# A change to a kernel

A Trainium2 kernel in raw Bass. Each change is traced through the code before it is run; then its result is given, and at the end why.

## The inputs

From the reference program:

~~~python
D_MODEL = 1024
BATCH = 1
SEQ = 4096
DEPTH = 1
DEC_BATCH = 1
DEC_SEQ = 32
PAST_LEN = 4096
CHUNK = 64
D_MIX = D_MODEL
D_A = D_MIX // 2
D_B = D_MIX - D_A
CONV_A = 3
CONV_B = 31
RMS_EPS = 1e-6
LN_EPS = 1e-5
D_IN = 4 * D_A + 3 * D_B
SPLITS = [D_A, 2 * D_A, 3 * D_A, 4 * D_A, 4 * D_A + D_B, 4 * D_A + 2 * D_B]
kernel_name = "hybrid_shortconv_conformerconv_stream_step"
_drawn_inputs = setup_inputs
def setup_inputs(seed: int = 0) -> dict:
    key = jax.random.key(seed)
    ks = jax.random.split(key, 14)
    f32 = jnp.float32
    return {
        "x_prompt": jax.random.normal(ks[0], (BATCH, SEQ, D_MODEL), f32),
        "x_sample": jax.random.normal(ks[1], (DEC_BATCH, DEC_SEQ, D_MODEL), f32),
        "state_conv_a": jax.random.normal(ks[2], (DEPTH, DEC_BATCH, CONV_A - 1, D_A), f32),
        "state_conv_b": 0.5 * jax.random.normal(ks[3], (DEPTH, DEC_BATCH, CONV_B - 1, D_B), f32),
        "norm_g": 1.0 + 0.02 * jax.random.normal(ks[4], (DEPTH, D_MODEL), f32),
        "w_in": jax.random.normal(ks[5], (DEPTH, D_MODEL, D_IN), f32) * D_MODEL ** -0.5,
        "conv_a_w": jax.random.normal(ks[6], (DEPTH, CONV_A, D_A), f32) * CONV_A ** -0.5,
        "conv_b_w": jax.random.normal(ks[7], (DEPTH, CONV_B, D_B), f32) * CONV_B ** -0.5,
        "conv_b_bias": 0.02 * jax.random.normal(ks[8], (DEPTH, D_B), f32),
        "ln_b_g": 1.0 + 0.02 * jax.random.normal(ks[9], (DEPTH, D_B), f32),
        "ln_b_b": 0.02 * jax.random.normal(ks[10], (DEPTH, D_B), f32),
        "w_out": jax.random.normal(ks[11], (DEPTH, D_MIX, D_MODEL), f32) * D_MIX ** -0.5,
        "final_norm_g": 1.0 + 0.02 * jax.random.normal(ks[12], (D_MODEL,), f32),
    }
def setup_inputs(seed=0):
    import zlib
    import numpy as np
    out = dict(_drawn_inputs(seed))
    spreads = {}
    factors = {'conv_b_bias': 6.37, 'ln_b_g': 8.0, 'ln_b_b': 8.0, 'final_norm_g': 2.888}
    for name, (base, spread) in spreads.items():
        noise = np.random.default_rng([zlib.crc32(name.encode()), seed]).standard_normal(out[name].shape)
        drawn = base * np.exp(spread * noise) if base else spread * noise
        out[name] = __import__('jax').numpy.asarray(drawn.astype(out[name].dtype))
    for name, factor in factors.items():
        out[name] = (out[name] * factor).astype(out[name].dtype)
    return out
~~~

## The kernel

This version passes the check below. Parts that the changes do not touch are left out, as marked.

~~~python
import concourse.bass as bass
from concourse import mybir
from contextlib import ExitStack
F32 = mybir.dt.float32
F32R = mybir.dt.float32r
I32 = mybir.dt.int32
ALU = mybir.AluOpType
ACT = mybir.ActivationFunctionType
P = 128
D = 1024
KC = D // P
DA = 512
JT = DA // P
SEQ, SAMPLE = 4096, 32
KA, KB = 3, 31
HA, HB = KA - 1, KB - 1
# ... lines 17 to 19 left out
TB = 460
PAD = BLOCKS * TB - SEQ - SAMPLE
S0, P0 = PAD, PAD + SAMPLE
TOK = BLOCKS * TB
STAT_COLS = 4
STAT_ROWS = TB // STAT_COLS
HALF = KC // 2
HC = HALF * P
SECTION = {"h": 0, "b": 1, "c": 2, "z": 3, "a": 4, "g": 5, "zb": 6}
ORDER = [(k, j) for j in range(JT) for k in ("ga", "hc", "bz")] + [("zz", 0), ("zz", 1)]
G14 = len(ORDER)
UNITS = 5
PERIODS = UNITS * G14
III = 4 * G14
PRODUCTS = 7 * III
FIRST_LOADED = 7 * G14
def kind(n):
    return ORDER[n % G14][0]
def which(n):
    return ORDER[n % G14][1]
def unit(n):
    return n // G14
def weight_tiles(g):
    k, q = ORDER[g]
    if k == "zz":
        return SECTION["zb"] * JT + 2 * q, SECTION["zb"] * JT + 2 * q + 1
    return SECTION[k[1] if k == "bz" else ("g" if k == "ga" else "h")] * JT + q, \
        SECTION["b" if k == "bz" else ("a" if k == "ga" else "c")] * JT + q
P1, P5, P6, P3, P7, P2, P4 = range(7)
WEIGHT_OF = {P1: 0, P2: 1, P4: 3}
SUM_OF = {P5: 0, P6: 1, P3: 2, P7: 3}
S1, S2, S4, S3 = range(4)
SUM_ORDER = [S1, S2, S4, S3]
# ... lines 53 to 57 left out
FIRST_LO = [P1, P2, P5, P3, P6, P7, P4]
QA, QB, QD, QC = 0, 1, 2, 3
QUARTER = {"A": QA, "B": QB, "D": QD, "C": QC}
TILE_QUARTER = "ADBC"
# ... lines 62 to 68 stand in the diff
        return {"ga": ["v1s", "v1"], "hc": ["u1s", "u1"] + taps, "bz": ["b1s", "b1", "zs", "z"], "zz": []}[kind(n)]
    return {"ga": ["v1"], "hc": ["u1"] + taps, "bz": ["b1", "z"], "zz": []}[kind(n)]
def pool_ops(n):
    if unit(n) == 0:
# ... lines 73 to 77 left out
def numbered(ops):
    at, c = {}, 0
# ... lines 80 to 84 left out
ACT_AT, DVE_AT, POOL_AT = numbered(act_ops), numbered(dve_ops), numbered(pool_ops)
# ... lines 86 to 92 left out
def period_of(k, u, j):
    return u * G14 + ORDER.index((k, j))
JOBS = UNITS * JT
ACC_W = [SAMPLE + HB + 2 * TB - P0, 2 * TB, 2 * TB, 2 * TB, TB]
CA_W = [SAMPLE + HA + 2 * TB - P0, 2 * TB, 2 * TB, 2 * TB, TB]
VW, UW = 968, 928
VP, UP = HB + SAMPLE + HB, HA + SAMPLE + HA
BLK0 = TB - P0
def tap_quota(n):
# ... lines 102 to 105 left out
        return 7
    if g == G14 - 1 and u < 3:
# ... lines 108 to 114 stand in the diff
    for n in range(PERIODS):
        quota = tap_quota(n)
        before[n], after[n] = [], []
        for part, limit in ((before[n], min(4 if n >= III else 6, quota)), (after[n], quota)):
# ... lines 119 to 125 stand in the diff
                    end[job] = n
    return before, after, end, todo
TAPS_BEFORE, TAPS_AFTER, JOB_END, TAPS_LEFT = tap_plan()
def conv_sent(job):
    return 32 * (job + 1) if job < JT else 32 * JT + 16 * (job + 1 - JT)
# ... lines 131 to 136 left out
ACC_BANK, STAT_BANK = 6, 7
FIRST_BANK = [7, 6]
def build_program(nc, A):
    ctx = ExitStack()
    with ctx:
        def sb(name, shape, dt=F32, scope=ctx):
            return scope.enter_context(nc.sbuf_tensor(name, shape, dt))
# ... lines 144 to 147 left out
        def sem(name):
            return ctx.enter_context(nc.semaphore(name))
# ... lines 150 to 152 left out
        rstd_d = nc.dram_tensor("rstd_spill", [1, BLOCKS * P * STAT_COLS], F32).ap()
# ... lines 154 to 170 left out
        x_var = sb("x_mean_square_eps", [P, 2 * STAT_COLS])
        x_rs = sb("x_rstd_columns", [P, 2 * STAT_COLS])
        ssq = sb("row_mean_sq", [P, 2])
        mean_sq = sb("row_mean_sq_eps", [P, 2])
# ... lines 175 to 181 stand in the diff
        row = sb("x_row", [P, D], F32, early)
        spread = sb("rstd_spread", [P, TB + 4], F32, early)
        xf, xf_f32 = sb_two("xf", [P, 7, 2 * HALF, TB], early)
# ... lines 185 to 191 stand in the diff
        wo, wo_f32 = sb_two("w_out_split", [P, KC, 2, D])
        cb0 = sb("conv_b_0", [P, JT, OB])
# ... lines 194 to 203 left out
        ps = ctx.enter_context(nc.psum_tensor("ps", [P, 8, 512], F32))
# ... lines 205 to 207 left out
        first_squares = [xf_f32[:, P6, :, :], xf_f32[:, P7, :, :]]
        def first_stats(b):
# ... lines 210 to 223 stand in the diff
                flat = xf_flat_f32 if f32 else xf_flat
                return flat[:, at:at + 2 * HC].rearrange("p (l m) -> p l m", l=2)
            slot = unit0_slot(i) if unit(n) == 0 else slot_of(7 * n + i)
            return (ring_f32 if f32 else ring)[:, slot, :, :]
# ... lines 228 to 243 left out
        def slot_of(q):
            return (q + 5) % 9
        def weights_in(q):
            return 16 * ((q - FIRST_LOADED) // 9 + 1)
# ... lines 248 to 274 stand in the diff
        mean_w_ready = sem("mean_weights_ready")
        first_sq = sem("first_blocks_squared")
# ... lines 277 to 292 left out
        xf_sum = sem("x_form_sums")
        xf_hi = sem("x_form_hi")
# ... lines 295 to 301 stand in the diff
        w_lo_w = sem("w_lo_of_weights")
        w_lo_s = sem("w_lo_of_sums")
        sums_out = [[sem(f"w_sums_out_{h}_{s}") for s in range(2)] for h in range(2)]
# ... lines 305 to 310 left out
        half_done = sem("half_tile_done")
# ... lines 312 to 315 left out
        summed = sem("first_tile_summed")
# ... lines 317 to 319 left out
        pool_made = sem("made_by_pool")
        taps_done = sem("taps_done")
        spill_ab = [sem(f"spilled_ab_{s}") for s in range(2)]
        spill_dc = [sem(f"spilled_dc_{s}") for s in range(2)]
        conv_out = sem("conv_out")
        v_state = [sem(f"state_b_out_{s}") for s in range(2)]
# ... lines 326 to 356 left out
        def need(eng, s, value):
            if not (isinstance(value, int) and value <= 0):
                eng.wait_ge(s, value)
# ... lines 360 to 364 left out
        def wait_evacuated(eng, n, t):
            if kind(n) == "zz" or t == 0:
                eng.wait_ge(act_made, ACT_AT[n, TILE_QUARTER[t]])
            else:
                eng.wait_ge(dve_made, DVE_AT[n, F2[kind(n)] + "1"])
        def wait_second_block(eng, n):
            eng.wait_ge(pool_made, POOL_AT[n, F2[kind(n)] + "2"])
        def wait_a_free(eng, n):
# ... lines 373 to 377 left out
            else:
                eng.wait_ge(dve_made, DVE_AT[m, F2[kind(m)] + "1"])
# ... lines 380 to 392 left out
        def wait_c_free(eng, n):
            m = n - 2
            if m >= 0 and kind(m) != "zz":
                eng.wait_ge(pool_made, POOL_AT[m, F2[kind(m)] + "2"])
# ... lines 397 to 407 stand in the diff
                m = period_of("hc", (h - 1) // JT, (h - 1) % JT)
                eng.wait_ge(dve_made, DVE_AT[m, "t2"])
# ... lines 410 to 453 left out
        def _(sp):
# ... lines 455 to 459 left out
            def prompt_rows(b):
                at = BLK0 + TB * (b - 1)
# ... lines 462 to 473 left out
            def send_rstd(w, b):
                sp.wait_ge(x_rstd, stat_count(w, b) + 2)
                at = P * STAT_COLS * (2 * w + b)
                dst = rstd_d[0, at:at + TB].rearrange("(r c) -> r c", c=STAT_COLS)
                sp.dma_start(dst, x_rs[0:STAT_ROWS, STAT_COLS * b:STAT_COLS * (b + 1)]).then_inc(rstd_out, 16)
            def spread_rstd(w, b):
                sp.wait_ge(rstd_out, 16 * stat_count(w, b))
                need(sp, x_scaled, 8 * (stat_count(w, b) - 1))
                at = P * STAT_COLS * (2 * w + b)
                sp.dma_start(spread[:, 0:TB], rstd_d[:, at:at + TB].to_broadcast([P, TB])).then_inc(x_spread, 16)
            def prepare_x(n, early):
                w, g = unit(n) + 1, n % G14
                if w > 4:
                    return
# ... lines 488 to 510 stand in the diff
                a = unit0_slot(PRODUCT_OF_SUM[2 * h])
                sp.dma_start(dst[:, 2 * h:2 * h + 2], ring[:, a:a + 2, :, :].bitcast(F32)).then_inc(
                    sums_out[h][g % 2], 16)
            def load_chunk(g, c, slot):
                src = A["w_in"][weight_tiles(g)[c // 2]].rearrange("p (c m) -> p c m", c=2)[:, c % 2]
                sp.dma_start(ring_f32[:, slot, 1, :], src).then_inc(ring_in[slot], 16)
            def load_form(q):
                g, i, slot = q // 7 % G14, q % 7, slot_of(q)
                if q < FIRST_LOADED + 2:
                    sp.wait_ge(w_sum, 4 * G14)
                    sp.wait_ge(w_lo_w, 3 * G14)
# ... lines 522 to 531 left out
                    sp.dma_start(ring[:, slot, :, :].bitcast(F32), src[:, SUM_OF[i]]).then_inc(ring_in[slot], 16)
            def load_late(r):
# ... lines 534 to 540 stand in the diff
                blocks = 1 if uu == 4 else 2
                cols = slice(2 * TB * uu, 2 * TB * uu + blocks * TB)
                if kind(n) == "bz":
                    sp.wait_ge(dve_made, DVE_AT[n, "z"])
                    sp.dma_start(outa_d[P * q:P * (q + 1), cols].rearrange("p (b t) -> p b t", t=TB),
                                 sets[:, s, QA:QA + blocks, :]).then_inc(spill_ab[s], 16)
                if kind(n) == "zz":
                    sp.wait_ge(act_made, ACT_AT[n, "A" if uu == 4 else "B"])
                    sp.dma_start(zb_d[2 * P * q:2 * P * q + P, cols].rearrange("p (b t) -> p b t", t=TB),
                                 sets[:, s, QA:QA + blocks, :]).then_inc(spill_ab[s], 16)
                    sp.wait_ge(act_made, ACT_AT[n, "D" if uu == 4 else "C"])
                    sp.dma_start(zb_d[2 * P * q + P:2 * P * (q + 1), cols].rearrange("p (b t) -> p b t", t=TB),
                                 sets[:, s, QD:QD + blocks, :]).then_inc(spill_dc[s], 16)
                if uu in (0, 4) and kind(n) in ("ga", "hc"):
                    stream = "sample" if uu == 0 else "prompt"
                    rows = slice(P * q, P * (q + 1))
                    if kind(n) == "ga":
                        job, at = JT * uu + q, SAMPLE if uu == 0 else TB
                        sp.wait_ge(dve_made, DVE_AT[n, "v1s" if uu == 0 else "v1"])
                        sp.dma_start(A[f"new_b_{stream}"][rows, :],
                                     v[:, job % 2, at:at + HB]).then_inc(v_state[job % 2], 16)
                    else:
                        at = SAMPLE if uu == 0 else TB
                        sp.wait_ge(dve_made, DVE_AT[n, "u1s" if uu == 0 else "u1"])
                        sp.dma_start(A[f"new_a_{stream}"][rows, :], u[:, at:at + HA]).then_inc(u_state, 16)
# ... lines 566 to 578 stand in the diff
                        store_conv(job)
            def load_wo(e):
                if e == 0:
                    sp.wait_ge(product_done, PRODUCTS)
                need(sp, wo_hi, e - 1)
                sp.dma_start(wo_f32[:, e, 1, :], A["w_out"][P * e:P * (e + 1), :]).then_inc(wo_in[e % 2], 16)
            def load_first(dst, dram, L, j, arrived):
                src = dram[P * j:P * (j + 1), ln_cols(L):ln_cols(L) + OB]
                sp.dma_start(dst[:, j, :], src).then_inc(arrived, 16)
            def first_loads(g, half):
                j = 2 * (g % 2) + half
                if g == 2 and half == 0:
                    sp.wait_ge(x8_lo, 2)
                    sp.wait_ge(conv_out, conv_sent(7))
# ... lines 593 to 598 left out
                if g in (4, 5):
# ... lines 600 to 608 stand in the diff
                w = ln_width(L)
                src = conv_d.rearrange("(j p) t -> p j t", p=P)[:, :, bass.ds(ln_cols(L), w)]
                sp.dma_start(cb[s][:, :, 0:w], src).then_inc(cb_in[s], 16)
            def load_mix(L, s):
# ... lines 613 to 615 left out
                for at, dram, arrived in ((0, outa_d, oa_in), (JT, zb_d, zt_in)):
                    src = dram.rearrange("(j p) t -> p j t", p=P)[:, :, bass.ds(ln_cols(L), w)]
                    sp.dma_start(MIX_F32[s][:, 0, at:at + JT, 0:w], src).then_inc(arrived[s], 16)
            for x in range(2):
                src = A["xT"][0, :, x].rearrange("p (k t) -> p k t", t=TB)
                sp.dma_start(st[:, x, :, :], src).then_inc(st_in[x], 16)
            sp.dma_start(gain[:, :], A["norm_g"]).then_inc(gain_in, 16)
# ... lines 623 to 631 stand in the diff
            store_sums(0, 1)
            store_sums(1, 0)
            for n in range(1, G14):
# ... lines 635 to 641 stand in the diff
                store_sums(n, 1)
                store_convs(n)
                spill(n - 1)
                prepare_x(n, False)
# ... lines 646 to 650 left out
            for n in range(G14, III):
                for i in range(7):
# ... lines 653 to 663 left out
                    else:
                        load_late(q - PRODUCTS)
            for n in range(III, PERIODS):
                g = n - III
# ... lines 668 to 679 stand in the diff
                if isinstance(R, int) and R == SAMPLE_ROWS:
                    return A[f"{name}_sample"]
                return A[f"{name}_prompt"][bass.ds(P * R, P), :]
# ... lines 683 to 699 left out
            sp.wait_ge(half_done, 4 * G14)
            load_residual(0, 0, P)
            sp.wait_ge(dve_made, DVE_AT[period_of("hc", 4, JT - 1), "u1"])
            sp.wait_ge(spill_ab[0], ab_sent(PERIODS - 2))
            sp.wait_ge(spill_dc[0], dc_sent(PERIODS - 2))
            sp.dma_start(fgain[:, :], A["final_norm_g"].to_broadcast([P, D])).then_inc(fg_in, 16)
# ... lines 706 to 718 left out
        def _(pool):
# ... lines 720 to 746 left out
            def x_scale(w, e):
                pool.wait_ge(x_gain, 16 * (w - 1) + e + 1)
                pool.wait_ge(x_spread, 16 * stat_count(w, e // KC))
                part = st[:, e // HALF, e % HALF, :]
                pool.tensor_tensor(part, part, spread[:, 0:TB], ALU.mult).then_inc(x_scaled, 1)
# ... lines 752 to 757 left out
            def prepare_x(n):
                w, g = unit(n) + 1, n % G14
                if w > 4:
                    return
                if g in (6, 7) or (g in (10, 11) and w < 4):
                    e = {6: 0, 7: 4, 10: 8, 11: 12}[g]
                    for x in range(e, e + 4):
                        x_scale(w, x)
# ... lines 766 to 772 stand in the diff
                to = [weights(g, i, True)[:, 1, :] for i in PRODUCT_OF_SUM]
                w11, w12, w21, w22 = [raw_weights(g, c) for c in range(4)]
                a, b, op = {S1: (w21, w22, ALU.add), S2: (to[S1], w11, ALU.subtract),
                            S4: (w12, to[S2], ALU.subtract), S3: (w11, w21, ALU.subtract)}[x]
                pool.tensor_tensor(to[x], a, b, op).then_inc(w_sum, 1)
            def sum_low_half(g, x):
                pool.wait_ge(w_hi_s, 4 * g + x + 1)
                if x in (S1, S2):
                    pool.wait_ge(w_sum, 4 * g + x + 2)
# ... lines 782 to 789 left out
            def rings_low(n):
# ... lines 791 to 796 stand in the diff
                pool.wait_ge(late_hi, r + 1)
                slot = late_slot(r)
                pool.tensor_tensor(ring[:, slot, 1, :], ring_f32[:, slot, 1, :], ring[:, slot, 0, :].bitcast(F32),
                                   ALU.subtract).then_inc(late_lo, 1)
            def edges(n):
                uu, q = unit(n), which(n)
                job = JT * uu + q
                if kind(n) == "ga":
                    wait_v_free(pool, job)
                    to = v[:, job % 2, 0:HB]
                    if uu == 0:
                        pool.wait_ge(const_in, 112)
                        pool.tensor_copy(to, hist_b[:, q, :]).then_inc(pool_made, 1)
                        pool.memset(v[:, job % 2, HB + SAMPLE:VP], 0.0).then_inc(pool_made, 1)
                    else:
                        pool.wait_ge(pool_made, POOL_AT[n - G14, "carry"])
                        pool.tensor_copy(to, v_carry[:, q, :]).then_inc(pool_made, 1)
                if kind(n) == "hc":
                    wait_u_free(pool, n)
                    if uu == 0:
                        pool.tensor_copy(u[:, 0:HA], hist_a[:, q, :]).then_inc(pool_made, 1)
                        pool.memset(u[:, HA + SAMPLE:UP], 0.0).then_inc(pool_made, 1)
                    else:
                        pool.wait_ge(pool_made, POOL_AT[n - G14, "carry"])
                        pool.tensor_copy(u[:, 0:HA], u_carry[:, q, :]).then_inc(pool_made, 1)
            def second_block(n):
# ... lines 823 to 827 left out
                if kind(n) == "ga":
                    at = VP + BLK0 if uu == 0 else HB + TB
# ... lines 830 to 832 left out
                if kind(n) == "hc":
                    at = UP + BLK0 if uu == 0 else HA + TB
                    pool.wait_ge(summed, 2 * n + 2)
                    pool.tensor_tensor(u[:, at:at + TB], second, sets[:, s, QB, :], ALU.mult).then_inc(pool_made, 1)
                if kind(n) == "bz":
                    at = HA + SAMPLE + BLK0 if uu == 0 else TB
                    pool.wait_ge(dve_made, DVE_AT[period_of("hc", uu, q), "t2"])
                    pool.tensor_tensor(ca[:, at:at + TB], ca[:, at:at + TB], second, ALU.mult).then_inc(pool_made, 1)
            def carry(n):
# ... lines 842 to 845 left out
                if kind(n) == "ga":
                    at = VW - HB if uu == 0 else 2 * TB
                    pool.tensor_copy(v_carry[:, q, :], v[:, q % 2, at:at + HB]).then_inc(pool_made, 1)
                else:
                    at = UP + BLK0 + TB - HA if uu == 0 else 2 * TB
# ... lines 851 to 866 left out
            def sum_low(L):
                w = ln_width(L)
                pool.wait_ge(ln_sum_hi, L + 1)
                pool.tensor_tensor(ta_split[:, 0, 0:w], ta[:, 0, 0:w], ta_split[:, 1, 0:w].bitcast(F32),
                                   ALU.subtract).then_inc(ln_sum_lo, 1)
# ... lines 872 to 896 left out
            weight_sum(1, S3)
            sum_low_half(1, S4)
            sum_low_half(1, S3)
# ... lines 900 to 921 stand in the diff
                g = n - III
                if n == III:
                    last_quarter(n - 1)
# ... lines 925 to 941 stand in the diff
            def step(L, s):
                for r, (R, rs, rows) in enumerate(row_tiles(L)):
# ... lines 944 to 951 left out
        def _(act):
# ... lines 953 to 965 left out
            def times_gain(w, e):
# ... lines 967 to 969 left out
                part = st[:, x, e % HALF, :]
                act.activation(part, part, ACT.Copy, scale=gain[:, k:k + 1]).then_inc(x_gain, 1)
# ... lines 972 to 975 left out
            def gains(n):
                w, g = unit(n) + 1, n % G14
                if w <= 4 and 2 <= g < 2 + 4 * blocks_of(w):
                    times_gain(w, 2 * g - 4)
# ... lines 980 to 986 stand in the diff
                act.wait_ge(w_sum, 4 * g + x + 1)
                i = PRODUCT_OF_SUM[x]
                act.activation(weights(g, i)[:, 0, :], weights(g, i, True)[:, 1, :], ACT.Copy).then_inc(w_hi_s, 1)
            def ring_high(n, i):
                act.wait_ge(ring_in[slot_of(7 * n + i)], weights_in(7 * n + i))
                act.activation(weights(n, i)[:, 0, :], weights(n, i, True)[:, 1, :], ACT.Copy).then_inc(ring_hi, 1)
            def rings_high(n):
# ... lines 994 to 999 stand in the diff
                slot = late_slot(r)
                act.wait_ge(ring_in[slot], late_weights_in(r))
                act.activation(ring[:, slot, 0, :], ring_f32[:, slot, 1, :], ACT.Copy).then_inc(late_hi, 1)
# ... lines 1003 to 1010 left out
            def form_high(w, i):
                x_slot_free(act, w, i)
                src = {P1: (x_scaled, 16 * (w - 1) + 4, 0), P2: (x_scaled, 16 * (w - 1) + 8, 1),
                       P3: (x_scaled, 16 * w, 3), P5: (xf_sum, 4 * w - 3, None), P7: (xf_sum, 4 * w - 2, 2),
                       P6: (xf_sum, 4 * w - 1, 0), P4: (xf_sum, 4 * w, None)}[i]
                act.wait_ge(src[0], src[1])
                for h in range(2):
                    k = slice(2 * h, 2 * h + 2)
                    of = xf_f32[:, i, HALF + 2 * h:HALF + 2 * h + 2, :] if src[2] is None else st[:, src[2], k, :]
                    act.activation(xf[:, i, k, :], of, ACT.Copy).then_inc(xf_hi, 1)
            def x8_high(r):
                act.wait_ge(x_scaled, 48 + 4 * (r // 2) + 4)
                act.wait_ge(product_done, product(III - 1, P1))
                act.activation(xf[:, 0, 2 * r:2 * r + 2, :], st[:, r // 2, 2 * (r % 2):2 * (r % 2) + 2, :],
                               ACT.Copy).then_inc(x8_hi, 1)
            FUNC = {"ga": ACT.Sigmoid, "zz": ACT.Silu, "hc": ACT.Copy, "bz": ACT.Silu}
            def evacuate(n, t):
# ... lines 1028 to 1031 left out
                act.activation(sets[:, n % 2, QUARTER[TILE_QUARTER[t]], :], ps[:, bank_of(n, t), 0:TB],
                               FUNC[kind(n)]).then_inc(act_made, 1)
            def copy(n, i, quarter, copied):
                bank = set_banks(n)[0 if i == P5 else 2]
                act.wait_ge(product_done, product(n, i))
                if i == P1 and n < 2:
                    act.wait_ge(w_sum, 4)
                    act.wait_ge(w_lo_w, 3)
                act.activation(sets[:, n % 2, quarter, :], ps[:, bank, 0:TB], ACT.Copy).then_inc(copied, 1)
            def gate_in_place(n):
                if kind(n) == "hc":
                    return
                s = n % 2
                for x, name in enumerate(act_ops(n)):
                    q = sets[:, s, QUARTER[name], :]
                    if name in "AB":
                        act.wait_ge(summed, 2 * n + x + 1)
                        act.activation(q, q, FUNC[kind(n)]).then_inc(act_made, 1)
                    else:
                        act.wait_ge(c22_made, n + 1)
                        src = ps[:, set_banks(n)[2], 0:TB] if name == "D" else q
                        if name == "D":
                            act.wait_ge(product_done, product(n, P4))
                        act.activation(q, src, FUNC[kind(n)]).then_inc(act_made, 1)
            def out_weight_high(e):
                act.wait_ge(wo_in[e % 2], 16 * (e // 2 + 1))
                act.activation(wo[:, e, 0, :], wo_f32[:, e, 1, :], ACT.Copy).then_inc(wo_hi, 1)
            def mixed_a_high(L, s):
# ... lines 1060 to 1066 stand in the diff
                w = ln_width(L)
                act.wait_ge(ln, ln_event(L, 1))
# ... lines 1069 to 1124 left out
            copy(0, P7, QC, copied_c)
            sum_high_half(1, S3)
            weight_high(1, P4)
# ... lines 1128 to 1138 stand in the diff
                if ends and w < 4:
                    form_high(w, P1)
                elif ends:
                    x8_high(0)
                    x8_high(1)
                wait_d_free(act, n)
# ... lines 1145 to 1168 stand in the diff
                gains(n)
            for r in late_split(III - 1, 2):
                late_high(r)
            for n in range(III, PERIODS):
                g = n - III
                for r in late_split(n, 0):
# ... lines 1175 to 1183 stand in the diff
                evacuate(n, 0)
                for r in late_split(n, 1):
# ... lines 1186 to 1215 left out
        def _(dve):
# ... lines 1217 to 1226 left out
            def first_x_scale(b, ks):
                dve.wait_ge(gain_in, 16)
                dve.wait_ge(first_spread, b + 1)
                for k in ks:
                    if k % HALF == 0:
                        dve.wait_ge(st_in[2 * b + k // HALF], 16)
                    part = st[:, 2 * b + k // HALF, k % HALF, :]
# ... lines 1234 to 1282 left out
            def form_low(w, i):
                dve.wait_ge(xf_hi, 14 * (w - 1) + 2 * i + 2)
                src = {P1: 0, P2: 1, P3: 3, P7: 2, P6: 0}.get(i)
                of = xf_f32[:, i, HALF:, :] if src is None else st[:, src, :, :]
                dve.tensor_tensor(xf[:, i, HALF:, :], of, xf[:, i, 0:HALF, :].bitcast(F32),
                                  ALU.subtract).then_inc(xf_lo, 1)
# ... lines 1289 to 1317 left out
                first_tile_made(n, "A")
# ... lines 1319 to 1327 left out
            def make_v(n):
                job = JT * unit(n) + which(n)
# ... lines 1330 to 1346 left out
            def gate_a(n):
# ... lines 1348 to 1351 left out
                if uu == 0:
# ... lines 1353 to 1358 left out
                    dve.wait_ge(pool_made, POOL_AT[n, "b2"])
                    dve.wait_ge(act_made, ACT_AT[n, "B"])
                    pair = sets[:, s, QA:QA + 2, :].rearrange("p b t -> p (b t)")
                    dve.tensor_tensor(pair[:, S0:P0], ca[:, 0:SAMPLE], pair[:, S0:P0], ALU.mult).then_inc(dve_made, 1)
# ... lines 1363 to 1368 left out
                dve.wait_ge(act_made, ACT_AT[n, "A" if uu == 4 else "B"])
                if uu < 4:
                    dve.wait_ge(pool_made, POOL_AT[n, "b2"])
                pair = sets[:, s, QA:QA + w // TB, :].rearrange("p b t -> p (b t)")
                dve.tensor_tensor(pair, ca[:, 0:w], pair, ALU.mult).then_inc(dve_made, 1)
            def tap(job, k):
# ... lines 1375 to 1383 stand in the diff
                    after(n, dve_ops(n)[-1])
                    dve.wait_ge(pool_made, POOL_AT[n, "edge" if uu == 4 else "v2"])
                    dve.tensor_scalar(part, window, wb[:, j, 0:1], bias_b[:, j:j + 1], ALU.mult,
                                      ALU.add).then_inc(taps_done, 1)
                else:
                    dve.scalar_tensor_tensor(dst, window, wb[:, j, k:k + 1], part, ALU.mult,
                                             ALU.add).then_inc(taps_done, 1)
            def taps(plan):
                for job, k in plan:
                    tap(job, k)
# ... lines 1394 to 1460 left out
            for n in range(1, III):
                w, g = unit(n) + 1, n % G14
                if n == 1:
                    weight_low(1, P4)
                elif n < G14:
# ... lines 1466 to 1488 stand in the diff
                    x8_low(1)
                    taps(TAPS_BEFORE[n])
# ... lines 1491 to 1550 left out
        def _(pe):
# ... lines 1552 to 1636 left out
            def channel_mean(L, split, done):
                w, dst = ln_width(L), ps[:, STAT_BANK, :]
# ... lines 1639 to 1691 left out
def kernel(**inputs):
# ... lines 1693 to 1698 left out
    n_tiles = g["w_in"].shape[2] // P
# ... lines 1700 to 1710 left out
        "w_in": c(g["w_in"][0].reshape(KC, P, n_tiles, P).transpose(2, 1, 0, 3)).reshape(n_tiles, P, D),
# ... lines 1712 to 1725 left out
    A, feed = {}, {}
    for name, a in arrays.items():
        feed[f"in_{name}"] = a
        A[name] = nc.dram_tensor(f"in_{name}", a.shape, _mybir.dt.from_np(a.dtype), kind="ExternalInput").ap()
    for name, shape in outs.items():
        A[name] = nc.dram_tensor(f"out_{name}", shape, F32, kind="ExternalOutput").ap()
# ... lines 1732 to 1736 left out
~~~

## The check

Each version is built for the chip and then run in the instruction-level simulator with its race detector on. The run must end, and the outputs must be finite and agree with the reference within bounds. A version can fail by a data race, a semaphore race, a deadlock, NaN or inf, wrong values, a read of memory that it has not written, or a refusal by the build. The simulator fills memory that was never written with NaN and refuses most reads of bytes that still belong to an earlier tile.

## Change 1, to the kernel above

~~~diff
--- before.py
+++ after.py
@@ -62,7 +62,7 @@
 def act_ops(n):
     if unit(n) == 4:
         return list("AD") if kind(n) == "zz" else list("A")
-    return {"zz": list("ABDC"), "hc": []}.get(kind(n), list("AB"))
+    return {"zz": list("DABC"), "hc": []}.get(kind(n), list("AB"))
 def dve_ops(n):
     taps = ["t0", "t1", "t2"]
     if unit(n) == 0:
@@ -108,7 +108,7 @@
         return 2
     if g == 0 and u < 4:
         return 3
-    return [9, 10, 11, 10, 12][u]
+    return [8, 11, 11, 10, 12][u]
 def tap_plan():
     todo = [(job, k) for job in range(JOBS) for k in range(KB)]
     before, after, end = {}, {}, {}
@@ -119,7 +119,7 @@
             while todo and len(before[n]) + len(after[n]) < limit:
                 job, k = todo[0]
                 made = period_of("ga", job // JT, job % JT) + 1
-                if n < made or (n == made and part is before[n]):
+                if n < made or (n == made and (part is before[n] or job < 4 * JT)):
                     break
                 part.append(todo.pop(0))
                 if k == KB - 1:
@@ -175,7 +175,7 @@
         rstd = sb("rstd", [P, 2])
         early = ExitStack()
         v = sb("v", [P, 2, VW], F32, early)
-        acc = sb("conv_b_out", [P, 944], F32, early)
+        spare_w = sb("w_raw_spare", [P, 2 * HC], F32, early)
         sets = sb("sets", [P, 2, 4, TB], F32, early)
         ca = sb("conv_a_acc", [P, 2 * TB], F32, early)
         u = sb("u", [P, UW], F32, early)
@@ -185,7 +185,7 @@
         st = sb("x_raw", [P, 4, HALF, TB], F32, early)
         ring, ring_f32 = sb_two("w_ring", [P, 9, 2, HC], early)
         early.close()
-        sb("late_gap_a", [P, 2 * VW + 944])
+        sb("late_gap_a", [P, 2 * VW + 2 * HC])
         fgain = sb("final_gain", [P, D])
         sb("late_gap_b", [P, 9064 - 3904])
         mix2, mix2_f32 = sb_two("mixed_1", [P, 2, 2 * JT, OB])
@@ -210,14 +210,13 @@
             return ps[0:STAT_ROWS, FIRST_BANK[b], 0:STAT_COLS]
         def unit0_slot(i):
             return (i + 6) % 9
+        def raw_tile(g, f):
+            if g == 0:
+                return sets[:, :, :, :].rearrange("p s q t -> p (s q t)")[:, 2 * HC * f:2 * HC * (f + 1)]
+            place = (2 * g - 1 - f) % 3
+            return spare_w[:, :] if place == 2 else ring_f32[:, 4 + place, :, :].rearrange("p l m -> p (l m)")
         def raw_weights(g, c):
-            flat = sets[:, :, :, :].rearrange("p s q t -> p (s q t)") if g == 0 else \
-                ring_f32[:, 4:6, :, :].rearrange("p c l m -> p (c l m)")
-            return flat[:, HC * c:HC * (c + 1)]
-        def raw_tile(g, f):
-            flat = sets[:, :, :, :].rearrange("p s q t -> p (s q t)") if g == 0 else \
-                ring_f32[:, 4:6, :, :].rearrange("p c l m -> p (c l m)")
-            return flat[:, 2 * HC * f:2 * HC * (f + 1)]
+            return raw_tile(g, c // 2)[:, HC * (c % 2):HC * (c % 2 + 1)]
         def weights(n, i, f32=False):
             if n == 1 and i in (P1, P2):
                 at = P4 * 2 * HALF * TB + (0 if i == P1 else 2 * HC)
@@ -248,27 +247,22 @@
         def weights_split(n, i):
             return 3 * (n - G14) + PRODUCT_OF_WEIGHT.index(i) + 1
         def late_slot(r):
-            return slot_of(PRODUCTS + r) if r < 36 else 5 + r % 4
+            return slot_of(PRODUCTS + r) if r < 45 else (1, 2, 5, 6, 7, 8)[(r - 45) % 6]
+        def late_before(r):
+            return max(p for p in range(r) if late_slot(p) == late_slot(r))
         def late_weights_in(r):
             slot = late_slot(r)
             return 16 * (len([q for q in range(FIRST_LOADED, PRODUCTS) if slot_of(q) == slot])
                          + len([x for x in range(r + 1) if late_slot(x) == slot]))
         def late_after(p):
-            if p < 27:
-                return p + 9
-            if 31 <= p < 35:
-                return p + 5
-            return p + 4 if 36 <= p < 4 * G14 - 4 else None
+            return next((r for r in range(p + 1, 4 * G14) if late_slot(r) == late_slot(p)), None)
         def late_split(n, part):
             g = n - III
             if g < 0:
                 return range(4) if part == 2 else ()
-            if g < 8:
-                return (range(4 * g + 4, 4 * g + 6), range(4 * g + 6, 4 * g + 8), ())[part]
-            if g == 8:
-                return ((), range(36, 38), range(38, 40))[part]
-            early = [4 * g + 3] if g > 9 else []
-            return (early, [4 * g + 4], [4 * g + 5, 4 * g + 6])[part] if g < G14 - 1 or part == 0 else ()
+            if g == G14 - 1:
+                return ()
+            return (range(4 * g + 4, 4 * g + 6), [4 * g + 6], [4 * g + 7])[part]
         const_in = sem("const_in")
         gain_in = sem("norm_g_in")
         ready0 = sem("pool_consts_ready")
@@ -295,7 +289,7 @@
         xf_lo = sem("x_form_lo")
         x8_hi = sem("x8_hi")
         x8_lo = sem("x8_lo")
-        w_in = [[sem(f"w_raw_in_{f}_{s}") for s in range(2)] for f in range(2)]
+        w_in = [[sem(f"w_raw_in_{f}_{s}") for s in range(3)] for f in range(2)]
         w_sum = sem("w_sums")
         w_hi_w = sem("w_hi_of_weights")
         w_hi_s = sem("w_hi_of_sums")
@@ -397,11 +391,9 @@
             need(eng, spill_dc[n % 2], dc_sent(m) if m >= 0 else 0)
         def wait_v_free(eng, job):
             if job >= 2:
-                eng.wait_ge(taps_done, KB * (job - 1))
-            if 2 <= job < 6:
-                eng.wait_ge(v_state[job % 2], 16 * (job // 2))
-            if job >= 18:
-                eng.wait_ge(v_state[job % 2], 48)
+                eng.wait_ge(conv_out, conv_sent(job - 2))
+        def conv_at(job):
+            return v[:, job % 2, KB - 1:KB - 1 + ACC_W[job // JT]]
         def wait_u_free(eng, n):
             h = JT * unit(n) + which(n)
             if h:
@@ -488,23 +480,22 @@
                 if early:
                     if g % 2 and g < 4 * blocks_of(w):
                         load_st(w, g // 2)
-                    if g == 6:
-                        spread_rstd(w, 0)
-                    if g == 10 and w < 4:
-                        spread_rstd(w, 1)
                 elif g == 5 or (g == 9 and w < 4):
                     send_rstd(w, (g - 5) // 4)
             def next_row(n):
                 w, g = unit(n) + 1, n % G14
                 if w <= 4 and 1 <= g <= 4 * blocks_of(w):
                     load_row(w, g - 1)
+                if w <= 4 and (g == 6 or (g == 10 and w < 4)):
+                    spread_rstd(w, (g - 6) // 4)
             def load_tile(g, f):
-                if g >= 2 and f == 0:
+                if f == 0 and g >= 2:
                     sp.wait_ge(w_sum, 4 * g)
-                    sp.wait_ge(w_lo_w, 3 * g - 1)
-                if g >= 2 and f == 1:
                     sp.wait_ge(w_lo_w, 3 * g)
-                sp.dma_start(raw_tile(g, f), A["w_in"][weight_tiles(g)[f]]).then_inc(w_in[f][g % 2], 16)
+                if f == 1 and g >= 3:
+                    sp.wait_ge(w_sum, 4 * g - 4)
+                    sp.wait_ge(w_lo_w, 3 * g - 4)
+                sp.dma_start(raw_tile(g, f), A["w_in"][weight_tiles(g)[f]]).then_inc(w_in[f][g % 3], 16)
             def store_sums(g, h):
                 dst = forms_d[g].rearrange("p (c l m) -> p c l m", c=4, l=2)
                 sp.wait_ge(w_lo_s, 4 * g + 2 * h + 2)
@@ -534,7 +525,7 @@
                 if r < 9:
                     sp.wait_ge(product_done, PRODUCTS + r - 8)
                 else:
-                    sp.wait_ge(half_done, r - 8 if r < 36 else (r - 4 if r < 40 else r - 3))
+                    sp.wait_ge(half_done, late_before(r) + 1)
                 load_chunk(r // 4, r % 4, late_slot(r))
             def spill(n):
                 uu, q, s = unit(n), which(n), n % 2
@@ -566,13 +557,15 @@
             def store_conv(job):
                 uu, j = job // JT, job % JT
                 sp.wait_ge(taps_done, KB * (job + 1))
+                need(sp, conv_out, conv_sent(job - 1) if job else 0)
+                done = conv_at(job)
                 dst = conv_d[P * j:P * (j + 1), :]
                 if uu == 0:
-                    sp.dma_start(dst[:, S0:P0], acc[:, 0:SAMPLE]).then_inc(conv_out, 16)
-                    sp.dma_start(dst[:, P0:2 * TB], acc[:, SAMPLE + HB:ACC_W[0]]).then_inc(conv_out, 16)
+                    sp.dma_start(dst[:, S0:P0], done[:, 0:SAMPLE]).then_inc(conv_out, 16)
+                    sp.dma_start(dst[:, P0:2 * TB], done[:, SAMPLE + HB:]).then_inc(conv_out, 16)
                 else:
                     at = 2 * TB * uu
-                    sp.dma_start(dst[:, at:at + ACC_W[uu]], acc[:, 0:ACC_W[uu]]).then_inc(conv_out, 16)
+                    sp.dma_start(dst[:, at:at + ACC_W[uu]], done).then_inc(conv_out, 16)
             def store_convs(n):
                 for job in range(JOBS):
                     if JOB_END.get(job) == n - 1:
@@ -600,9 +593,9 @@
                     load_first(mix1_f32[:, 0, 0:JT, :], outa_d, 0, j, first_oa)
                 if g in (6, 7):
                     load_first(mix1_f32[:, 0, JT:, :], zb_d, 0, j, first_zt)
-                if g == 8 and half == 0:
-                    sp.wait_ge(half_done, 31)
-                if g in (8, 9):
+                if g == 10 and half == 0:
+                    sp.wait_ge(half_done, 40)
+                if g in (10, 11):
                     load_first(cb1, conv_d, 1, j, first_cb[1])
             def load_cb(L, s):
                 sp.wait_ge(ln, ln_event(L - 2, LN_OPS))
@@ -623,9 +616,8 @@
             for x in range(2, 4):
                 src = A["xT"][1, :, x % 2].rearrange("p (k t) -> p k t", t=TB)
                 sp.dma_start(st[:, x, :, :], src).then_inc(st_in[x], 16)
-            for g in range(2):
-                for f in range(2):
-                    load_tile(g, f)
+            for g, f in ((0, 0), (0, 1), (1, 1), (1, 0), (2, 1)):
+                load_tile(g, f)
             for dst, src in consts:
                 sp.dma_start(dst, src).then_inc(const_in, 16)
             store_sums(0, 0)
@@ -635,7 +627,8 @@
                 next_row(n)
                 if n + 1 < G14:
                     load_tile(n + 1, 0)
-                    load_tile(n + 1, 1)
+                    if n + 2 < G14:
+                        load_tile(n + 2, 1)
                 else:
                     load_form(FIRST_LOADED)
                 prepare_x(n, True)
@@ -668,12 +661,12 @@
                 if g < KC:
                     load_wo(g)
                 for c in range(4):
+                    if late_after(4 * g + c) is not None:
+                        load_late(late_after(4 * g + c))
                     if c == 1:
                         store_convs(n)
                     if c == 2:
                         spill(n - 1)
-                    if late_after(4 * g + c) is not None:
-                        load_late(late_after(4 * g + c))
                     if c in (0, 2):
                         first_loads(g, c // 2)
             def rows_of(R, name):
@@ -766,7 +759,7 @@
             def weight_sum(g, x):
                 if x == S1:
                     for f in range(2):
-                        pool.wait_ge(w_in[f][g % 2], 16 * (g // 2 + 1))
+                        pool.wait_ge(w_in[f][g % 3], 16 * (g // 3 + 1))
                 elif x in (S2, S4):
                     pool.wait_ge(w_sum, 4 * g + x)
                 wait_slot_free(pool, g, PRODUCT_OF_SUM[x])
@@ -791,6 +784,7 @@
                 if n >= G14:
                     ring_low(n, P2)
                     ring_low(n, P4)
+            def next_ring_low(n):
                 if G14 <= n + 1 < III:
                     ring_low(n + 1, P1)
             def late_low(r):
@@ -900,22 +894,23 @@
             for n in range(1, III):
                 last_quarter(n - 1)
                 edges(n - 1)
+                rings_low(n)
                 if kind(n - 1) != "ga":
                     second_block(n - 1)
                     carry(n - 1)
                 next_rstd(n)
+                prepare_x(n)
                 if n < G14 - 1:
-                    for x in SUM_ORDER:
+                    for x in (S1, S2, S4):
                         weight_sum(n + 1, x)
-                else:
-                    rings_low(n)
                 if kind(n - 1) == "ga":
                     second_block(n - 1)
                     carry(n - 1)
                 if n < G14 - 1:
+                    weight_sum(n + 1, S3)
                     for x in SUM_ORDER:
                         sum_low_half(n + 1, x)
-                prepare_x(n)
+                next_ring_low(n)
             for r in late_split(III - 1, 2):
                 late_low(r)
             for n in range(III, PERIODS):
@@ -925,17 +920,17 @@
                 edges(n - 1)
                 second_block(n - 1)
                 carry(n - 1)
-                if g == 10:
+                if g == 5:
+                    sum_low(0)
+                if g == 13:
                     a_low(0, 0)
                 for part in range(3):
                     for r in late_split(n, part):
                         late_low(r)
                     if part == 1 and 1 <= g <= KC:
                         out_weight_low(g - 1)
-                if g == 5:
+                if g == 4:
                     sums(0, 0)
-                if g == 6:
-                    sum_low(0)
                 if g == 13:
                     sums(1, 1)
                     sum_low(1)
@@ -980,7 +975,7 @@
                     times_gain(w, 2 * g - 3)
             def weight_high(g, i):
                 c = WEIGHT_OF[i]
-                act.wait_ge(w_in[c // 2][g % 2], 16 * (g // 2 + 1))
+                act.wait_ge(w_in[c // 2][g % 3], 16 * (g // 3 + 1))
                 wait_slot_free(act, g, i)
                 act.activation(weights(g, i)[:, 0, :], raw_weights(g, c), ACT.Copy).then_inc(w_hi_w, 1)
             def sum_high_half(g, x):
@@ -994,6 +989,7 @@
                 if n >= G14:
                     ring_high(n, P2)
                     ring_high(n, P4)
+            def next_ring_high(n):
                 if G14 <= n + 1 < III:
                     ring_high(n + 1, P1)
             def late_high(r):
@@ -1060,7 +1056,7 @@
                 w = ln_width(L)
                 wait_mix(act, first_oa, oa_in, L, s)
                 if isinstance(L, int) and L == 0:
-                    act.wait_ge(half_done, 36)
+                    act.wait_ge(half_done, 45)
                 act.activation(MIX[s][:, 1, 0:JT, 0:w], MIX_F32[s][:, 0, 0:JT, 0:w],
                                ACT.Copy).then_inc(a_hi, 1)
             def squares(L, s):
@@ -1128,11 +1124,12 @@
             for n in range(1, III):
                 u0, w, g = n < G14, unit(n) + 1, n % G14
                 begins, ends = g == 0, g == G14 - 1
-                if begins:
-                    form_high(unit(n), P7)
                 if u0 and n > 1:
                     weight_high(n, P2)
                     weight_high(n, P4)
+                rings_high(n)
+                if begins:
+                    form_high(unit(n), P7)
                 if n > 1:
                     wait_a_free(act, n)
                     copy(n, P1, QA, copied_a)
@@ -1145,24 +1142,25 @@
                 copy(n, P5, QD, copied_d)
                 if begins:
                     form_high(unit(n), P2)
-                rings_high(n)
                 wait_b_free(act, n)
                 copy(n, P6, QB, copied_b)
                 if begins:
                     form_high(unit(n), P4)
+                gate_in_place(n - 1)
+                if ends and w < 4:
+                    form_high(w, P5)
+                elif ends:
+                    x8_high(2)
+                    x8_high(3)
                 if n + 1 < G14:
                     weight_high(n + 1, P1)
-                gate_in_place(n - 1)
-                if ends and w == 4:
-                    x8_high(2)
-                    x8_high(3)
                 wait_c_free(act, n)
                 copy(n, P7, QC, copied_c)
+                next_ring_high(n)
                 if n + 1 < G14:
                     for x in SUM_ORDER:
                         sum_high_half(n + 1, x)
                 if ends and w < 4:
-                    form_high(w, P5)
                     form_high(w, P6)
                     form_high(w, P3)
                 squares_of_rows(n)
@@ -1175,9 +1173,9 @@
                     late_high(r)
                 if n == III:
                     gate_in_place(n - 1)
-                if g == 6:
+                if g == 5:
                     sum_high(0)
-                if g == 9:
+                if g == 12:
                     mixed_a_high(0, 0)
                 if g == 13:
                     silus(0, 0)
@@ -1375,9 +1373,13 @@
                 uu, j = job // JT, job % JT
                 w = ACC_W[uu]
                 window, part = v[:, job % 2, k:k + w], acc_ps[:, 0:w]
-                dst = acc[:, 0:w] if k == KB - 1 else part
-                if k == KB - 1 and job:
-                    dve.wait_ge(conv_out, conv_sent(job - 1))
+                dst = part
+                if k == KB - 1:
+                    dst = conv_at(job)
+                    if uu in (0, 4):
+                        dve.wait_ge(v_state[job % 2], 16 * (len([x for x in range(job % 2, job + 1, 2) if x // JT in (0, 4)])))
+                    if uu < 4:
+                        dve.wait_ge(pool_made, POOL_AT[period_of("ga", uu, j), "carry"])
                 need(dve, taps_done, KB * job + k)
                 if k == 0:
                     n = period_of("ga", uu, j)
@@ -1466,23 +1468,23 @@
                     weight_low(n, P2)
                     weight_low(n, P4)
                 if g == 0:
-                    form_low(unit(n), P3)
+                    form_low(unit(n), P7)
                 first_tile_sums(n - 1)
                 if g == 0:
                     form_sum(unit(n), 3)
-                    form_low(unit(n), P7)
                     form_low(unit(n), P2)
                     finish(n - 1)
                     form_low(unit(n), P4)
                     taps(TAPS_BEFORE[n])
                 elif g == G14 - 1 and w < 4:
+                    taps(TAPS_BEFORE[n])
                     finish(n - 1)
                     form_low(w, P1)
                     for step in range(3):
                         form_sum(w, step)
                     form_low(w, P5)
                     form_low(w, P6)
-                    taps(TAPS_BEFORE[n])
+                    form_low(w, P3)
                 elif g == G14 - 1:
                     finish(n - 1)
                     x8_low(0)
~~~

### Trace

1. Hunks in order.
- `act_ops`: zz order ABDC becomes DABC, which feeds `ACT_AT` and `gate_in_place`.
- `tap_quota`, `tap_plan`: the quotas change, and for jobs below 16 taps start one period later.
- `acc` (944 columns) becomes `spare_w` (1024); `late_gap_a` grows to match.
- `raw_tile`: three rotating places (ring slots 4 and 5, and `spare_w`). `w_in` has three semaphores per half.
- `late_slot`, `late_before`, `late_after`, `late_split`: new ring schedule, six slots from r = 45.
- `wait_v_free` waits on `conv_out`. The last tap writes in place through `conv_at`.
- SP: `spread_rstd` moves into `next_row`; new `load_tile` waits and order; `load_late` moves first in its step; the `cb1` load moves to g = 10 with `half_done` 40.
- Pool: `rings_low` is split, `prepare_x` moves earlier, sums and `a_low` move.
- ACT: `rings_high` is split, `form_high(P5)` and `x8_high` move, `mixed_a_high` waits 45.
- DVE: `form_low` and `taps` are reordered.

2. Raw tiles. The load order (1,1), (1,0), (2,1), (2,0), (3,1) has indices 0 to 4, and each tile replaces index minus 3. Tile (2,0) replaces (1,1) and waits `w_sum` 8 and `w_lo_w` 6, which covers every reader. Tile (3,1) replaces (1,0) and waits `w_sum` 8 and `w_lo_w` 5. Is 5 too few? The missing low split is P4 of g = 1, which reads chunk 3 in tile 1, not tile 0. The general `3 * g - 4` omits the same P4. At g = 13 the next user of slots 4 and 5 is `load_form(98)` and (99), which wait `w_sum` 56 and `w_lo_w` 42.

3. `w_in[f][g % 3]`, wait `16 * (g // 3 + 1)`: g = 0 needs 16 and g = 3 needs 32. Load (3,1) is issued after `w_lo_w` 5, hence after g = 0 was consumed.

4. In-place last tap. For k = 30 the window is `v[:, s, 30:30+w]` and `conv_at` is the same range, so elements line up. Tap 29 is waited by `need(dve, taps_done, KB * job + k)`. The carry copy is waited for units 0 to 3. `v_state` for job 16 asks 16 * 3 = 48, from jobs 0, 2, 16. `ACC_W[0]` is 938 if P0 is 44, and 30 + 938 = 968 = `VW`. The store slices 0:32 and 62:938 fit.

5. Can `wait_v_free` on `conv_out` cycle? With the visible quotas, unit 0 gives 8 taps from period 2: job 0 ends in period 5 and job 1 in period 9 (64 of 62). Job 3 is made for period 9, and its edges run in Pool period 10, while SP sends job 1 in its period 10. SP first waits `w_sum` 44, `w_lo_w` 33 and `w_lo_s` 44, all available before that edge. Job 2 ends at 14 (93 taps), and job 4's edges run at 15. Two tap-quota conditions and the SP form loop are left out, so later units are not fully provable; no cycle shows.

6. Late slots. (397 + r) % 9 gives r = 36→1, 39→4, 44→0; then 45→1, 46→2, 47→5, 50→8, 51→1, 55→7. `late_before`: 45→36, 47→40, 51→45, 55→49. `load_late` at step p waits `half_done` p + 1, matching its own step. `late_split` gives g = 0: 4,5 | 6 | 7; g = 5: 24,25 | 26 | 27; g = 12: 52,53 | 54 | 55. All 56 are covered with the initial four. Which late buffers lie over slots 1 and 2 is left out.

7. Memory growth is 80 columns, 320 bytes; the total cannot be formed. Relative positions hold, since `spare_w` and the gap grow equally.

8. Order of `act_ops` inside `gate_in_place`, a function no hunk edits. Its lines:
`for x, name in enumerate(act_ops(n)):` and `act.wait_ge(summed, 2 * n + x + 1)` for names in "AB".
Before, A had x = 0 and B had x = 1: waits 2n + 1 and 2n + 2. With `list("DABC")`, D has x = 0, A has 1, B has 2: A waits 2n + 2 and B waits 2n + 3. For other kinds A and B remain 0 and 1, so only zz moves.

9. Does `summed` reach 2n + 3 for that tile? `second_block` waits `summed, 2 * n + 2` for the second sum of tile n, so a tile accounts for two increments. 2n + 3 is therefore the first sum of tile n + 1.

10. First zz, n = 12. ACT period 13 calls `gate_in_place(12)`, and B waits `summed` 27, the first sum of tile 13. DVE makes it through `first_tile_sums(n - 1)` in its period 14. Before that, in period 13 (g = 13, w = 1), DVE runs `form_low(w, P5)`, waiting `xf_hi` 0 + 2 * 1 + 2 = 4. ACT has given 2 from `form_high(w, P1)`; the next 2 come from `form_high(w, P5)`, which the change places after `gate_in_place(n - 1)`. ACT's queue is in order, as is DVE's: the Trainium skill's page on TensorE states strict FIFO for both. ACT waits for DVE period 14, and DVE waits for ACT behind the gate.

11. Could an earlier path release it? The first sum of tile 13 stands behind `form_low(w, P5)` in DVE's queue, so it cannot come earlier. The end gives the same answer: n = 55 asks 113, while 56 tiles times two give 112. Unit 4 uses `evacuate`, and `act_ops` there is separate. The body of `first_tile_sums` is left out, but the unchanged 2n + 2 waits fix its rate.

12. Remaining places. D waiting `c22_made` n + 1 and product P4 before A is satisfiable, since both come from the tile itself. `x_scale` at g = 6 needs gains e 0 to 3, done by g = 3. At g = 5 `sum_high(0)` follows Pool's `sums(0, 0)` at g = 4, with no cycle.

13. Weighing. The riskiest unproved places are the overlay of slots 1 and 2 and the tight `conv_out` waits. Ahead of both, and certain on every schedule, is the shifted `summed` wait at tile 12. The forecast is that ACT and DVE will block each other in period 13, a deadlock.

Verdict before the run: it deadlocks (chance of passing: 4 in 100).

### Result

The version deadlocked.

~~~text
DeadlockException: Deadlock detected!
simulate(): machine quiescent with 12 timeline(s) still parked — deadlock:
  Core 0: ACT waits for DVE, DVE waits for ACT.
  The program has branches, so an instruction said to be still to come may never run.
  Core 0: ACT is stuck at I-3708 (Activation, kernel.py:1045): first_tile_summed (Sem163) is 26 and must be >= 27. DVE I-5939 (TensorTensor, kernel.py:1297) would add 1, but comes 5 instructions after I-5930, where DVE is stuck; 85 more instructions would add to it.
  Core 0: DVE is stuck at I-5930 (TensorTensor, kernel.py:1285): x_form_hi (Sem125) is 2 and must be >= 4. ACT I-3713 (Activation, kernel.py:1016) would add 1, but comes 3 instructions after I-3708, where ACT is stuck; 39 more instructions would add to it.
  Core 0: SP is stuck at I-261 (DMACopy, kernel.py:540): made_by_scalar (Sem165) is 18 and mus
~~~

## Trying a fix

Step 10 found this fault. B of `gate_in_place(12)` is the parked Activation: `summed` is 26, and B asks 27. DVE is parked in `form_low(1, P5)` with `xf_hi` at 2 of 4. The count must follow the quarter's name, not its place in `act_ops`.

~~~diff
--- before.py
+++ after.py
@@ -1039,8 +1039,8 @@
                     return
                 s = n % 2
-                for x, name in enumerate(act_ops(n)):
+                for name in act_ops(n):
                     q = sets[:, s, QUARTER[name], :]
                     if name in "AB":
-                        act.wait_ge(summed, 2 * n + x + 1)
+                        act.wait_ge(summed, 2 * n + "AB".index(name) + 1)
                         act.activation(q, q, FUNC[kind(n)]).then_inc(act_made, 1)
                     else:
~~~

A now waits 25 and B 26 at tile 12; the message shows 26 reached, so ACT can go on to `form_high(1, P5)` and release DVE. D stays first, guarded by `c22_made` and product P4. No space or semaphore count changes. The risk is a second fault behind this one, in the `conv_out` waits, the late slots over buffers in left-out lines, or an unseen reader of quarter D. Passing seems likely. Chance of passing: 79 in 100.

The patched version passed the check.

The run confirms that A and B of a zz tile no longer stop ACT, and that no second fault shows in the simulator; the patched version was not run on a chip. The patch cures the fault and keeps D first. Putting the old order ABDC back would give 25 and 26 as well, but would take that line of the change back. Hunks were not tested singly.

## Why change 1 failed

The deciding rule is that an in-order queue cannot pass an unmet wait, and here each of two queues held the other's missing increment behind its own wait. The Trainium skill's TensorE page calls the ScalarE and VectorE queues strict FIFO, and its page on hangs lists unsatisfiable waits as a cause. Before the change, ABDC put A and B at positions 0 and 1, so position and sum agreed. A chip would hang too (not run).

The trace in hindsight. Steps 8 to 10 decided it and hold. `form_high(w, P5)`, which step 10 says the change places after `gate_in_place(n - 1)`, stood behind that gate in the old code too, so its move is no part of the cause.

Step 9 inferred two increments per tile from the `2 * n + 2` wait of `second_block`, since the body of `first_tile_sums` is left out. The message supports it: 26 so far, one from I-5939 and 85 more make the 112 of step 11.

Step 5 rested partly on left-out quotas, and step 6 left the overlay of slots 1 and 2 open. The repair touches neither, and the patched version passed, which settles both for the simulator only.

To carry over. When a list that fixes instruction order is permuted, find every loop that enumerates it and recompute each semaphore threshold derived from the position, including in functions that the diff does not edit.
